# A change to a kernel

A Trainium2 kernel in raw Bass. Each change is traced through the code before it is run; then its result is given, and at the end why.

## The inputs

From the reference program:

~~~python
D_MODEL = 1024
BATCH = 1
SEQ = 256
DEPTH = 2
GRID_W = 64
CTX_LEN = 256
HEAD_DIM = 64
N_SLOTS = D_MODEL // HEAD_DIM
CONV_CH = D_MODEL // 2
CONV_W = 3
NA_HEADS = N_SLOTS // 2
NA_ROWS = 8
NA_COLS = 16
SWA_HEADS = N_SLOTS // 2
SWA_KV_HEADS = max(1, SWA_HEADS // 4)
SWA_WINDOW = 128
BLOCK = 128
DIFF_HEADS = N_SLOTS // 4
D_FF = 256 * math.ceil(8 * D_MODEL / 3 / 256)
N_EXPERTS = 8
TOP_K = 2
D_FF_EXPERT = D_FF // 2
ROPE_THETA = 10000.0
EPS = 1e-6
NEG = -1e30
N_EVEN = (DEPTH + 1) // 2
N_ODD = DEPTH // 2
NA_W = NA_HEADS * HEAD_DIM
EV_Q = 3 * CONV_CH + NA_W
EV_KV = 2 * NA_W
EV_OUT = CONV_CH + NA_W
C_Q = SWA_HEADS * HEAD_DIM
C_KV = SWA_KV_HEADS * HEAD_DIM
D_QK = DIFF_HEADS * 2 * HEAD_DIM
D_V = DIFF_HEADS * 2 * HEAD_DIM
OD_Q = C_Q + D_QK
OD_KV = 2 * C_KV + D_QK + D_V
OD_OUT = C_Q + D_V
DEPTH_2 = 1
A_HEAD_DIM = 64
A_HEADS_PER_GROUP = 4
A_GROUPS = ((128, 1), (512, 4), (2048, 16))
A_HEADS = A_HEADS_PER_GROUP * len(A_GROUPS)
B_HEADS = 8
B_NOPE = 64
def setup_inputs(seed=0):
    out = dict(first_inputs(seed))
    for name, value in second_inputs(seed + 1).items():
        if name != "x":
            out[name + "_2"] = value
    return out
def setup_inputs(seed=0):
    import zlib
    import numpy as np
    out = dict(_drawn_inputs(seed))
    spreads = {}
    factors = {'ev_q_g': 8.0,
     'ev_k_g': 8.0,
     'ev_rpb': 8.0,
     'od_cq_g': 8.0,
     'od_ck_g': 8.0,
     'od_sink': 8.0,
     'od_dq_g': 8.0,
     'od_dk_g': 5.448,
     'od_lam_q1': 3.032,
     'od_lam_k2': 5.406,
     'b_gate_2': 8.0,
     'mla_q_norm_2': 3.251,
     'od_subln_g': 3.112}
    for name, (base, spread) in spreads.items():
        noise = np.random.default_rng([zlib.crc32(name.encode()), seed]).standard_normal(out[name].shape)
        drawn = base * np.exp(spread * noise) if base else spread * noise
        out[name] = jnp.asarray(drawn.astype(out[name].dtype))
    for name, factor in factors.items():
        out[name] = (out[name] * factor).astype(out[name].dtype)
    return out
~~~

## The kernel

This version passes the check below. Parts that the changes do not touch are left out, as marked.

~~~python
import math
from contextlib import ExitStack
import numpy as np
import concourse.bass as bass
from concourse import mybir
F32 = mybir.dt.float32
R32 = mybir.dt.float32r
U32 = mybir.dt.uint32
I32 = mybir.dt.int32
ALU = mybir.AluOpType
ACT = mybir.ActivationFunctionType
AX = mybir.AxisListType
D = 1024
# ... lines 14 to 16 left out
KT = D // 128
(IDN, SEL, ROPC, ROPS, RAC, RAS, RMC, RMS, COLM, IOT, REV, NCORE) = (
    0, 128, 384, 448, 512, 528, 544, 576, 608, 672, 680, 808)
IOTS, UPPER, ONES, NMOE = 0, 128, 256, 384
SWAM, DILM, NCONST = NCORE + NMOE, NCORE + NMOE + 512, NCORE + NMOE + 2048
# ... lines 22 to 58 left out
    col = np.arange(64)
    c0 = np.clip(col - 8, 0, 48)
# ... lines 61 to 81 left out
class Queue:
# ... lines 83 to 85 left out
    def __call__(self, fn, *waits, dma=None):
        t = Tok(self.name)
        self.cur.append((self.wanted(waits), fn, t, dma))
# ... lines 89 to 91 left out
    def wanted(self, waits):
        ws, todo = [], list(waits)
# ... lines 94 to 116 left out
    def last(self):
        return self.done
    def number(self, sem):
        n = 0
        for _, _, t, dma in walk(self.items):
# ... lines 122 to 124 left out
    def emit(self, eng, flag, items=None, seen=None):
        seen = {} if seen is None else seen
        for x in self.items if items is None else items:
# ... lines 128 to 130 left out
            if isinstance(x, Branch):
                steps = {}
                for _, _, t, dma in walk(x.items):
                    sm, v, by = (dma[0], dma[1], 16) if dma else (t.sem, t.val, 1)
# ... lines 135 to 160 left out
        self.items, self.waits = [], waits
# ... lines 162 to 167 left out
class Slot:
    def __init__(self, ap, sem=None):
        self.ap, self.sem, self.n, self._free, self.held = ap, sem, 0, [], False
    @property
    def free(self):
        return self._free
    @free.setter
    def free(self, toks):
        self._free, self.held = toks, False
class Ring:
    def __init__(self, slots):
        self.slots, self.at = slots, 0
    def take(self, hold=True):
        s = self.slots[self.at % len(self.slots)]
        self.at += 1
        assert not (hold and s.held)
        s.held = hold
        return s
# ... lines 186 to 189 left out
def _build(nc, ctx, I, cst_d, scr_d, out_d, stage):
    def sb(name, cols, dt=F32):
        return ctx.enter_context(nc.sbuf_tensor(name, [128, cols], dt))
    def sem(name):
        return ctx.enter_context(nc.semaphore(name))
    pe, act, dve, pool, sp = (Queue(n) for n in ("pe", "act", "dve", "pool", "sp"))
    engines = {"pe": pe, "act": act, "dve": dve, "pool": pool, "sp": sp}
    def dma(q, out, in_, s, count, *waits):
        q(lambda e: e.dma_start(out, in_).then_inc(s, 16), *waits, dma=(s, count))
        d = Tok("dma")
        d.sem, d.val = s, count
        return d
    def fence():
        return [q.last() for q in (pe, act, dve, pool)]
    open_phases = []
    def finish(flag=None):
        while open_phases:
            open_phases[-1].close()
        return _finish(nc, ctx, engines, h_t, hready, out_d, s_out, dma, sem, flag)
    cst = sb("cst", NCORE)
    ident = cst[:, IDN:IDN + 128]
    H = sb("H", 4 * D)
# ... lines 212 to 218 stand in the diff
    GBC = sb("GBC", 2048)
    SM = sb("SM", 320)
    EXPO = sb("EXPO", 2)
    growring = Ring([Slot(ctx.enter_context(nc.sbuf_tensor(f"GROW{i}", [5, 512], F32)), sem(f"s_grow{i}")) for i in range(2)])
    PS = [Slot(ctx.enter_context(nc.psum_tensor(f"ps{i}", [128, 512], F32))) for i in range(8)]
# ... lines 224 to 227 left out
    ring8 = Ring(PS)
# ... lines 229 to 233 left out
    s_bias = sem("s_bias")
# ... lines 235 to 237 left out
    class Phase:
        count = 0
        def __init__(self):
            self.stack = ExitStack()
            open_phases.append(self)
            Phase.count += 1
            self.name = f"ph{Phase.count}_"
            self.n = 0
        def __call__(self, cols, dt=F32, parts=128):
            self.n += 1
            return self.stack.enter_context(nc.sbuf_tensor(f"{self.name}{self.n}", [parts, cols], dt))[:, :]
        def pair(self, cols):
            return self(cols, R32), self(cols, R32)
        def slots(self, n, cols, dt=F32):
            return Ring([Slot(self(cols, dt)) for _ in range(n)])
# ... lines 253 to 272 stand in the diff
        return x.rearrange("p (k n) -> p k n", k=k)
    ahead = []
    def wload(src, k, n):
        s, p = rawring.take(), pairring.take()
# ... lines 277 to 279 left out
        t = dma(sp, v3(raw, k), src.rearrange("(k p) n -> p k n", p=128), s.sem, s.n, s.free)
        free = list(p.free)
# ... lines 282 to 285 left out
        s.free = [a, d]
# ... lines 287 to 289 left out
    def parts(src, dst, *waits):
        hi, lo = dst
        a = act(lambda e: e.activation(hi, src, ACT.Copy), *waits)
        d = dve(lambda e: e.tensor_tensor(lo, src, hi.bitcast(F32), ALU.subtract), a, *waits)
        return [a, d]
    def sub(x, *idx):
        return tuple(y[idx] for y in x)
    def mm3(out, L, R, start, stop, *waits):
# ... lines 298 to 301 left out
    def mm(out, lhsT, rhs, start, stop, *waits):
        return pe(lambda e: e.matmul(out, lhsT, rhs, start=start, stop=stop), *waits)
# ... lines 304 to 308 left out
    def ts(q, out, a, s1, op0, s2, op1, *waits):
        if op1 is None:
            return q(lambda e: e.tensor_scalar(out, a, s1, None, op0), *waits)
        return q(lambda e: e.tensor_scalar(out, a, s1, s2, op0, op1), *waits)
    def stt(out, a, s, b, op0, op1, *waits):
        return dve(lambda e: e.scalar_tensor_tensor(out=out, in0=a, scalar=s, in1=b, op0=op0, op1=op1), *waits)
    def af(out, in_, func, *waits, bias=None, scale=None, accum=None):
        kw = {}
        if bias is not None:
            kw["bias"] = bias
        if scale is not None:
            kw["scale"] = scale
        if accum is not None:
            kw["accum_out"] = accum
        return act(lambda e: e.activation(out, in_, func, **kw), *waits)
    def copy(q, out, in_, *waits):
        if q is act:
            return af(out, in_, ACT.Copy, *waits)
        return q(lambda e: e.tensor_copy(out, in_), *waits)
    turn = [0]
# ... lines 329 to 334 stand in the diff
    def load(q, out, in_, s, cell):
        cell[0] += 16
        return dma(q, out, in_, s, cell[0])
# ... lines 338 to 341 left out
    at = 0
    vec_loads = []
    for name, src, n in (
        ("c", I["c"][0], 8), ("cc", I["c_ctx"], 8), ("n1a", I["norm1_g"][0], 8), ("n1b", I["norm1_g"][1], 8),
        ("n2a", I["norm2_g"][0], 8), ("n2b", I["norm2_g"][1], 8), ("mixpre", I["norm_mix_pre_2"], 8),
        ("mlppre", I["norm_mlp_pre_2"], 8), ("conv", I["ev_conv_w"][0].rearrange("a b -> (a b)"), 12),
        ("qn", I["mla_q_norm_2"], 4), ("kvn", I["mla_kv_norm_2"], 2), ("sub", I["od_subln_g"][0], 1),
    ):
# ... lines 350 to 359 left out
    for n, (o, i_) in enumerate(vec_loads):
# ... lines 361 to 371 left out
    b0.free = [t_vt]
    sg = af(SM[:, 24:40], VT[:, 0:16], ACT.Silu, t_vt)
    t_st = parts(SM[:, 24:40].rearrange("p (v k) -> p k v", v=2), (STQ[:, :, 0:2], STQ[:, :, 2:4]), sg)
    def col(name, k=0):
        return VT[:, rows[name] + k:rows[name] + k + 1]
    modring = Ring(PS[5:6])
    def modulation(l, part, dst, banks, nv=2, rows=False, free=None):
        out, st = {}, {}
        def product(half, kh):
            at = part * D + half * 512
            w, tw, s = wload(I["ada_w"][l, kh * 512:kh * 512 + 512, at:at + 512], 4, 512)
            if kh == 0:
                st["b"] = modring.take()
                g = st["g"] = growring.take()
                g.n += 16
                st["bias"] = dma(pool, g.ap[4:5, :], I["ada_b"][l:l + 1, at:at + 512], g.sem, g.n, list(g.free))
            b = st["b"]
            for k in range(4):
                for i in range(2):
                    t = mm(b.ap[0:4, :], STQ[:, kh * 4 + k, :], w[i][:, k, :], kh + k + i == 0,
                           kh + k + i == 5, tw, t_st, b.free)
            s.free = [t]
            if kh == 1:
                g = st["g"]
                r = copy(dve, g.ap[0:4, :], b.ap[0:4, :], t, list(g.free))
                b.free = [r]
                st[half] = (g, [r, st["bias"]])
        def spread(half):
            g, ready = st[half]
# ... lines 401 to 420 left out
        return [lambda: product(0, 0), lambda: product(0, 1), third, lambda: product(1, 1), lambda: spread(1)], out
    SS = SM[:, 40:72]
    nss = [0]
# ... lines 424 to 442 stand in the diff
            b = ring6.take()
            for k in range(k0, k0 + 2):
                for t in range(2):
# ... lines 446 to 467 stand in the diff
        return ((lambda k: sc[:, 2 * k + v:2 * k + v + 1]), (lambda k: sh[:, 2 * k + v:2 * k + v + 1]), [t] + tok)
    def head_norm(src, nh, hd, dst, ready, ss, sq, *waits):
        w = nh * hd
        a = af(sq[:, 0:w], src, ACT.Square, ready, *waits)
# ... lines 472 to 474 left out
        t2 = tt(dve, dst.rearrange("p (h d) -> p h d", d=hd), src.rearrange("p (h d) -> p h d", d=hd),
                ss[:, 0:nh].rearrange("p (h o) -> p h o", o=1).broadcast_to([128, nh, hd]), ALU.mult, r, *waits)
        return t2
    def attention(units, P, PT, after, filler=()):
        filler = list(filler)
        n = len(units)
        ps, pts = Ring([Slot(p) for p in P]), Ring([Slot(p) for p in PT])
        per = -(-len(filler) // max(n, 1)) if filler else 0
        def scores(u):
            u["P"] = []
            for i, (qs, keys) in enumerate(u["qk"]):
                b = ring5.take()
# ... lines 487 to 493 stand in the diff
                tot = at
                at = 0
                for kap, kn, mask in keys:
                    if mask is not None and not u.get("skew"):
# ... lines 498 to 547 left out
    def residual(dst, ps, g, tmp, *waits):
        t = tt(dve, tmp, ps, g, ALU.mult, *waits)
        t2 = tt(pool, dst, dst, tmp, ALU.add, t, *waits)
        return t, t2
    def proj(x, nt, K, src, n, ready, banks, last=True):
        bs = [banks.take() for _ in range(nt)]
        kc = 2048 // n
        for k0 in range(0, K, kc):
            m = min(kc, K - k0)
# ... lines 557 to 566 stand in the diff
    def feat(x, src, f0, m, ntok, ready, banks):
        w, tw, s = wload(src[:, f0 * 128:(f0 + m) * 128], KT, m * 128)
        per = 512 // ntok
        res = []
        for j in range(m):
            if j % per == 0:
                b = banks.take()
            o = (j % per) * ntok
            for k in range(KT):
                p = mm3(b.ap[:, o:o + ntok], sub(w, slice(None), k, slice(j * 128, (j + 1) * 128)),
                        sub(x, slice(None), k, slice(0, ntok)), k == 0, k == KT - 1, tw, ready, b.free)
            if j % per == per - 1 or j == m - 1:
                res.append((b, p))
        s.free = [p]
        return res
    hready = [t_h] * 4
    def out_proj(w_src, yT, yready, nt, gate, gtok, tmps, tmpfree):
        ends = [None] * nt
        for half in range(2):
            for t, (b, p) in enumerate(proj(yT, nt, KT, w_src[:, half * 512:half * 512 + 512], 512, yready, ring6)):
                tm = tmps[(half * nt + t) % len(tmps)]
                g = gate[:, (t // 2) * D + half * 512:(t // 2) * D + half * 512 + 512]
                t1, t2 = residual(h_t[t][:, half * 512:half * 512 + 512], b.ap[:, :], g, tm.ap, p, gtok, tm.free,
                                  tmpfree, hready[t])
                b.free = [t1]
                tm.free = [t2]
# ... lines 593 to 622 stand in the diff
    for i in range(2):
        for rr in range(2):
            for h in range(8):
# ... lines 626 to 642 stand in the diff
    def turn_all():
        while turns:
            turns.pop(0)()
    def turn_qk(which, t, xq, n_):
# ... lines 647 to 664 stand in the diff
            xq, ss, sq = xqr.take(), ssn.take(), sqr.take()
            n_ = head_norm(b.ap[:, :], 8, 64, xq.ap, p, ss.ap, sq.ap, xq.free, ss.free, sq.free, f0)
            b.free = [n_]
            ss.free = [n_]
# ... lines 669 to 685 stand in the diff
            bu.free = [e2]
            cv3 = CV.rearrange("p (s t) -> p s t", s=2)
            e3 = ts(dve, cv3, CU3[:, :, 0:256], VT[:, rows["conv"] + j:rows["conv"] + j + 1], ALU.mult, None, None,
# ... lines 689 to 697 left out
    f1 = fence()
    LA.close()
    LB = Phase()
    YNT = v3(LB.pair(2048), 4)
    P = [LB(512) for _ in range(4)]
# ... lines 703 to 708 stand in the diff
    fill = st_g1 + st_a + st_b
    NEGM, DEN = SM[:, 144:176], SM[:, 176:208]
    units = []
    y_ready = []
    def finish_tile(bank, den, tok, nh, hd, yslot, dstT, at, *waits):
# ... lines 714 to 717 left out
        bank.free = [e]
        return to_T(yslot, e, nh * hd // 128, dstT, at, *waits)
    def to_T(yslot, e, nchunk, dst, at, *waits):
# ... lines 721 to 723 left out
        yslot.free = [t]
        src = b.ap[:, 0:nchunk * 128].rearrange("p (c t) -> p c t", c=nchunk)
        r = parts(src, sub(dst, slice(None), slice(0, nchunk), slice(at, at + 128)), t, *waits)
        b.free = r
        return r
    for t in range(4):
        ob = oring.take(False)
# ... lines 731 to 743 stand in the diff
                if h == 7:
                    y_ready.append(finish_tile(ob, DEN[:, t * 8:t * 8 + 8], tok, 8, 64, yn_slots[t % 2],
                                               YNT, t * 128, f1))
            units.append(dict(skew=True, qk=[(q, keys)], v=v, o=ob.ap[:, h * 64:(h + 1) * 64], neg=[NEGM[:, n_:n_ + 1]],
                              den=[DEN[:, n_:n_ + 1]], pre=[qk_done, t_bm], done=done,
                              ofree=(lambda ob=ob, h=h: ob.free if h == 0 else None)))
    attention(units, P, PTb, f1, fill)
# ... lines 751 to 756 stand in the diff
    dep = [r_sh2["t"], r_sc2["t"]]
    f3 = fence()
    LB.close()
    L0.close()
    LF = Phase()
    AT4 = v3(LF.pair(4096), KT)
    LX = Phase()
    XS, TM = LX.slots(2, 1024), LX.slots(3, 512)
    gr = [mod_group("n2a", sh2, sc2, v, dep) for v in range(2)]
    a_ready = norm_T(h_t[0:2], hready[0:2], XS, TM, gr[0], AT4, 0, f3) + \
        norm_T(h_t[2:4], hready[2:4], XS, TM, gr[1], AT4, 256, f3)
    f4 = fence()
    LX.close()
    HID = v3(LF.pair(11 * 512), 11)
# ... lines 771 to 777 stand in the diff
    st3, r_sh2 = modulation(1, 3, sh2b, ring7)
    st4, r_sc2 = modulation(1, 4, sc2b, ring7)
    fill += st + st2 + st3 + st4
# ... lines 781 to 783 left out
    for blk in range(2):
        hid_ready = [None] * 11
        for f0_ in range(0, 11, 2):
# ... lines 787 to 791 left out
            for j in range(m):
                sl, th = SIL.take(), THD.take()
                e1 = af(sl.ap, r1[j][0].ap[:, :], ACT.Silu, r1[j][1], sl.free, f4)
# ... lines 795 to 802 left out
        for half in range(2):
            res = proj([sub(HID, slice(None), k) for k in range(11)], 4, 11,
                       I["ffn_w2"][0, blk * 1408:(blk + 1) * 1408, half * 512:half * 512 + 512], 512, hid_ready, ring7)
            for t, (b, p) in enumerate(res):
                tm = TMPS[t]
# ... lines 808 to 820 left out
    f5 = fence()
# ... lines 822 to 825 left out
    sh1, sc1, sh2, sc2 = sh1b, sc1b, sh2b, sc2b
    f5 = fence()
    LF.close()
# ... lines 829 to 840 stand in the diff
        dma(act, GAIN[:, i * 64:(i + 1) * 64], I[nm].broadcast_to([128, 64]), s_l1, c_l1[0], f5)
    for i, nm in enumerate(("od_lam_q1", "od_lam_k1", "od_lam_q2", "od_lam_k2")):
        c_l1[0] += 16
        dma(act, LV[:, i * 64:(i + 1) * 64], I[nm].broadcast_to([128, 64]), s_l1, c_l1[0], f5)
# ... lines 845 to 847 left out
    dma(act, SNK, I["od_sink"].broadcast_to([128, 8]), s_l1, c_l1[0], f5)
    c_l1[0] += 16
    t_l1 = dma(act, MSK, cst_d[:, SWAM:SWAM + 512], s_l1, c_l1[0], f5)
    LX = Phase()
# ... lines 852 to 859 stand in the diff
    sinv = cst[:, ROPS:ROPS + 64].rearrange("p (i q f) -> p i q f", i=2, q=2)
    GN = GAIN.rearrange("p (g q h f) -> p g q h f", g=4, q=2, h=2)
    for g in range(4):
        sc = 0.125 if g in (0, 2) else 1.0
# ... lines 864 to 870 left out
    t = dve(lambda e: e.tensor_reduce(LM[:, 0:2], LP.rearrange("p (a b) -> p a b", a=2), AX.X, ALU.add), t, dve.last())
    t = af(LM[:, 2:4], LM[:, 0:2], ACT.Exp, t, f5)
    t = tt(dve, LM[:, 4:5], LM[:, 2:3], LM[:, 3:4], ALU.subtract, t)
    t_lam = ts(dve, LM[:, 4:5], LM[:, 4:5], LAM_INIT, ALU.add, None, None, t)
# ... lines 875 to 883 stand in the diff
    SQ = Ring([Slot(A3(512)) for _ in range(2)])
    qk_done = []
    def rope(x, g, i, nh, dst, tmp, ready, *waits):
# ... lines 887 to 889 left out
        a = tt(dve, dst.rearrange("p (h f) -> p h f", h=nh), x.rearrange("p (h f) -> p h f", h=nh), tc, ALU.mult,
               ready, t_tab, *waits)
        for r_ in range(2):
            tsv = TS5[:, g, i, :, r_, :].rearrange("p (o q) f -> p o q f", o=1).broadcast_to([128, nh, 2, 16])
            b = tt(pool, t4[:, :, :, r_, :], x4[:, :, :, 1 - r_, :], tsv, ALU.mult, ready, t_tab, *waits)
        return tt(dve, dst, dst, tmp, ALU.add, a, b)
    def qkv_unit(b, at, w, g, t, p, dst3, dup):
        nh = w // 64
        xn, xr, xt, sq, ss = XN.take(), XR.take(), XT.take(), SQ.take(), ssn.take()
        n_ = head_norm(b.ap[:, at:at + w], nh, 64, xn.ap[:, 0:w], p, ss.ap, sq.ap, xn.free, ss.free, sq.free, f6)
        ss.free = sq.free = [n_]
# ... lines 901 to 908 left out
        xn.free = [r]
        nc_ = w // 128
        if dup:
# ... lines 912 to 915 left out
            nc_ = nh
        src = xr.ap[:, 128:384] if dup else xr.ap
        def later():
            b2 = ring8.take()
# ... lines 920 to 928 stand in the diff
    for c0, w_, kind in ((0, 512, "cq"), (512, 512, "dq"), (1024, 256, "ckv"), (1280, 512, "dk"), (1792, 512, "dv")):
        res = proj(AT4, 2 if kind in ("cq", "dq") else 4, KT, I["od_w_in"][0, :, c0:c0 + w_], w_, a_ready, ring8)
# ... lines 931 to 949 left out
    P = [XN.slots[0].ap, XN.slots[1].ap, XR.slots[0].ap, XR.slots[1].ap, XR.slots[3].ap, TC, TS]
# ... lines 951 to 955 left out
    for t in range(2):
        ob = oring.take(False)
# ... lines 958 to 966 stand in the diff
                if h == 7:
                    r = slice(t * 8, t * 8 + 8)
                    a = tt(dve, RD[:, r], SNK, NEGM[:, r], ALU.add, tok)
# ... lines 970 to 977 left out
    for t in range(2):
        ob = oring.take(False)
        for h in range(4):
# ... lines 981 to 987 stand in the diff
                if h == 3:
                    ys = yn_slots[t % 2]
                    ss, sq = ssn.take(), dslots[0]
# ... lines 991 to 996 left out
            units.append(dict(qk=qk, v=v, o=ob.ap[:, h * 128:(h + 1) * 128],
                              neg=[NEGM[:, n_:n_ + 1], NEGM[:, n_ + 1:n_ + 2]],
                              den=[DEN[:, n_:n_ + 1], DEN[:, n_ + 1:n_ + 2]], dd=DEN[:, n_:n_ + 2],
                              rd=RD[:, n_:n_ + 2], lam=LM[:, 4:5], diff=True, pre=[qk_done, t_lam, t_sub], done=done,
# ... lines 1001 to 1007 stand in the diff
    f9 = fence()
    A3.close()
    M = Phase()
    XSP = [M.pair(1024) for _ in range(2)]
    CM = M(NMOE)
    GATE, SELM, RANK = M(16), M(16), M(16)
    RW = M(64).rearrange("p (k e) -> p k e", k=KT)
    LG, MX, IX = M(16), M(16), M(16)
    IXu, FLG = M(16, U32), M(2, I32)
    MACC = [M(1024) for _ in range(2)]
# ... lines 1018 to 1020 left out
    LX = Phase()
    XS = LX.slots(2, 1024)
    XT32 = LX(2048).rearrange("p (k t) -> p k t", k=KT)
    dep = [r_sh2["t"], r_sc2["t"]]
    sc_, sh_, gt = mod_group("n2b", sh2, sc2, 0, dep)
    x_ready = []
    for t in range(2):
        ss = SS[:, t:t + 1]
# ... lines 1029 to 1033 left out
    a_ready = []
    for k0 in range(0, KT, 2):
# ... lines 1036 to 1043 left out
        b.free = [e]
# ... lines 1045 to 1051 left out
    b.free = [e]
    iot = cst[:, IOT:IOT + 8]
    gate_t = []
    for t in range(2):
# ... lines 1056 to 1070 left out
        b2 = stt(SELM[:, r], iot, IX[:, t * 8 + 1:t * 8 + 2], SELM[:, r], ALU.is_equal, ALU.add, b1)
# ... lines 1072 to 1083 left out
    b.free = [t_rank, m]
    f10 = fence()
    LX.close()
    PM = [v3(M(1024, R32), 8) for _ in range(2)]
    XG = v3(M.pair(1024), KT)
    TMG = M.slots(2, 512)
    SIL, HD = M.slots(2, 512), M.slots(2, 512)
# ... lines 1091 to 1097 stand in the diff
    onehot = {}
    def make_onehot(base, free):
        for ex in range(8):
            for t in range(2):
                c = t * 8 + ex
                src = CM[:, IOTS:IOTS + 128]
# ... lines 1104 to 1112 left out
    def gather(ex):
        b = ring8.take()
        for t in range(2):
            p = tr(b.ap[:, t * 128:(t + 1) * 128], PM[t][:, ex, :].bitcast(F32), onehot[ex, t], b.free)
        pt = ptr.take()
        e = copy(act, pt.ap, b.ap[:, 0:256], p, pt.free, f10)
        b.free = [e]
        toks = []
        for kb in range(2):
            b = ring8.take()
            for j in range(4):
                k = kb * 4 + j
                for t in range(2):
                    for i in (1, 0):
                        p = mm(b.ap[:, j * 128:(j + 1) * 128], XSP[t][i][:, k * 128:(k + 1) * 128], PM[t][:, ex, :],
                               t == 0 and i == 1, t == 1 and i == 0, b.free, x_ready, onehot[ex, t])
            tm = TMG.take()
            for j in range(4):
                k = kb * 4 + j
                o_, i_ = tm.ap[:, j * 128:(j + 1) * 128], b.ap[:, j * 128:(j + 1) * 128]
                if kb == 0:
                    a = ts(dve, o_, i_, sc_(k), ALU.mult, sh_(k), ALU.add, p, gt, tm.free, f10)
                else:
                    a = af(o_, i_, ACT.Identity, p, gt, tm.free, f10, scale=sc_(k), bias=sh_(k))
            b.free = [a]
            w_ = parts(v3(tm.ap, 4), sub(XG, slice(None), slice(kb * 4, kb * 4 + 4)), a, XGf)
            tm.free = w_
            toks.append(w_)
        return pt, e, toks
    def hidden(ex, f0_, fw, ready):
        b1, b3 = ring8.take(), ring8.take()
        for k0 in (0, 4):
# ... lines 1145 to 1153 left out
        e1 = af(sl.ap[:, 0:fw], b1.ap[:, 0:fw], ACT.Silu, p1, sl.free, f10)
        b1.free = [e1]
        e2 = tt(dve, hd.ap[:, 0:fw], sl.ap[:, 0:fw], b3.ap[:, 0:fw], ALU.mult, e1, p, hd.free, f10)
        b3.free = [e2]
        sl.free = [e2]
# ... lines 1159 to 1164 left out
        hd.free = [p]
        r = parts(b.ap[:, 0:fw].rearrange("p (k n) -> p k n", k=n),
                  sub(HT, slice(None), slice(f0_ // 128, f0_ // 128 + n)), p, HTf)
        b.free = r
        return r
    def scatter(ex, pt, pte, yr):
        for t in range(2):
            for half in range(2):
# ... lines 1173 to 1176 left out
                dst = MACC[t][:, hs]
# ... lines 1178 to 1184 left out
        pt.free = [p]
        YPf[:] = [p]
    CH = ((0, 512), (512, 512), (1024, 384))
    def experts():
        nxt = gather(0)
        late = None
        for ex in range(8):
            pt, pte, ready = nxt
            hs_ = [hidden(ex, *CH[0], ready)]
            if late:
                scatter(*late)
            hs_.append(hidden(ex, *CH[1], ready))
            rd = [turn_hidden(hs_[0][0], hs_[0][1], *CH[0])]
# ... lines 1198 to 1203 stand in the diff
                w, tw, s_ = wload(I["moe_w2"][0, ex, k0 * 128:(k0 + m_) * 128, :], m_, 1024)
                for k in range(k0, k0 + m_):
                    for half in range(2):
                        p = mm3(yb[half].ap[:, :], sub(HT, slice(None), k),
                                sub(w, slice(None), k - k0, slice(half * 512, half * 512 + 512)), k == 0, k == 10, tw,
                                rd, yb[half].free)
# ... lines 1210 to 1217 stand in the diff
                r = parts(yb[half].ap[:, :], sub(YP, slice(None), slice(half * 512, half * 512 + 512)), p, YPf)
                yb[half].free = r
                yr.append(r)
# ... lines 1221 to 1236 left out
        hready[t] = tt(dve, h_t[t], h_t[t], MACC[t], ALU.add, a, hready[t])
    f11 = fence()
# ... lines 1239 to 1242 left out
    S = Phase()
# ... lines 1244 to 1247 left out
    GA = [S(2048) for _ in range(2)]
    QA = v3(S(6 * 256), 6)
    KA = v3(S(6 * 256), 6)
    VA = v3(S(2 * 768), 2)
    QCT = v3(S.pair(4 * 256), 4)
    KCT = v3(S.pair(2 * 256), 2)
    KPE = S(64)
# ... lines 1255 to 1260 stand in the diff
    XS, TM = LX.slots(2, 1024), LX.slots(3, 512)
    a_ready = norm_T(h_t[0:2], hready[0:2], XS, TM, ((lambda k: col("mixpre", k)), None, [t_vt]), AT2, 0, f11)
    f12 = fence()
    LX.close()
    qk_done = []
    for n in range(6):
        res = proj(AT2, 2, KT, I["w_in_2"][:, n * 384:(n + 1) * 384], 384, a_ready, ring8)
        turn_all()
        for t, (b, p) in enumerate(res):
# ... lines 1270 to 1275 left out
            sc = 0.125 if n < 2 else 1.0
# ... lines 1277 to 1302 left out
    for c0, w_, wr, nm, dst in ((2304, 512, 512, "qn", QCT), (2816, 288, 256, "kvn", KCT)):
# ... lines 1304 to 1340 left out
        rt.free = [r]
# ... lines 1342 to 1356 left out
    SC = Phase()
    MSK = SC(1536)
    P = [SC(256) for _ in range(4)]
    PTb = [SC(256) for _ in range(2)]
    YA = [Slot(SC(256)) for _ in range(2)]
    QM, KM = v3(SC(2048), 8), v3(SC(2048), 8)
# ... lines 1363 to 1462 left out
        rt.free = rtb.free = [r]
        kpe = KPE[:, t * 32:(t + 1) * 32].rearrange("p (o f) -> p o f", o=1).broadcast_to([128, 8, 32])
        kr = copy(pool, k4[:, :, 64:96], kpe, t_kpe[t], f14, kfree)
        for x_, dst, dep_ in ((x4, QM, [r]), (k4, KM, [es, kr])):
# ... lines 1467 to 1500 left out
    for nm, x, k_, rdy, off in (("w_o_a_2", OAT, 2, ya_ready, 0), ("w_o_b_2", OBT, 4, yb_ready, 1024)):
# ... lines 1502 to 1512 left out
    for t in range(2):
        for kb in range(2):
            b = ring8.take()
            for j in range(4):
                k = kb * 4 + j
                tp = tr(b.ap[:, j * 128:(j + 1) * 128], GA[t][:, k * 128:(k + 1) * 128], e1s[t, kb], b.free)
# ... lines 1519 to 1522 left out
    def post_norm(ybufs, yready, gain, gtok, junk):
        res = []
        a = None
        for t in range(2):
            ss = SS[:, t:t + 1]
# ... lines 1528 to 1537 left out
    for half in range(2):
        for t, (b, p) in enumerate(proj(mixT, 2, KT, I["w_out_2"][:, half * 512:half * 512 + 512], 512, m_ready, ring8)):
            e = copy(either(), YO[t][:, half * 512:half * 512 + 512], b.ap[:, :], p, f17)
            b.free = [e]
            yr[t].append(e)
# ... lines 1543 to 1548 stand in the diff
    S.close()
    T = Phase()
    PG2 = T(1024)
# ... lines 1552 to 1554 left out
    LX = Phase()
    XS, TM = LX.slots(2, 1024), LX.slots(3, 512)
    a_ready = norm_T(h_t[0:2], hready[0:2], XS, TM, ((lambda k: col("mlppre", k)), None, [t_vt]), AT2, 0, f18)
    f19 = fence()
# ... lines 1559 to 1565 stand in the diff
    for f0_ in range(0, 32, 2):
        for b, p in feat(AT2, I["w_ff1_2"], f0_, 2, 256, a_ready, ring4):
            r, q = RL.take(), RL.take()
# ... lines 1569 to 1576 left out
    for k0 in range(0, 32, 2):
        w, tw, s = wload(I["w_ff2_2"][k0 * 128:(k0 + 2) * 128, :], 2, 1024)
# ... lines 1579 to 1588 left out
        s.free = [p]
    hready[0:2] = post_norm(YO, yr, PG2, t_pg, JK)
    return finish(FLG[0:1, 0:1])
def _finish(nc, ctx, engines, h_t, hready, out_d, s_out, dma, sem, flag):
    sp = engines["sp"]
    for t in range(2):
        last = dma(sp, out_d[0, t * 128:(t + 1) * 128, :], h_t[t], s_out, 16 * (t + 1), hready[t])
# ... lines 1596 to 1615 left out
def kernel(**inputs):
# ... lines 1617 to 1628 left out
    out_d = nc.dram_tensor("out_0", (1, 256, D), F32, kind="ExternalOutput").ap()
# ... lines 1630 to 1633 left out
~~~

## The check

Each version is built for the chip and then run in the instruction-level simulator with its race detector on. The run must end, and the outputs must be finite and agree with the reference within bounds. A version can fail by a data race, a semaphore race, a deadlock, NaN or inf, wrong values, a read of memory that it has not written, or a refusal by the build. The simulator fills memory that was never written with NaN and refuses most reads of bytes that still belong to an earlier tile.

## Change 1, to the kernel above

~~~diff
--- before.py
+++ after.py
@@ -212,7 +212,7 @@
     h_t = [H[:, t * D:(t + 1) * D] for t in range(4)]
     rawring = Ring([Slot(sb(f"raw{i}", 2048), sem(f"s_raw{i}")) for i in range(2)])
     more_raws = [Slot(None, sem(f"s_more{i}")) for i in range(3)]
-    pairring = Ring([Slot((sb(f"whi{i}", 2048, R32), sb(f"wlo{i}", 2048, R32))) for i in range(3)])
+    pairring = Ring([Slot((sb(f"whi{i}", 2048, R32), sb(f"wlo{i}", 2048, R32))) for i in range(2)])
     VT = sb("VT", 256)
     MODT = sb("MODT", 128)
     STQ = sb("STQ", 32, R32)[:, :].rearrange("p (k v) -> p k v", v=4)
@@ -253,20 +253,20 @@
         def close(self):
             open_phases.remove(self)
             self.stack.close()
-    def more_slots(phase, n, m, free):
-        for x in more_raws[:n]:
-            x.ap = phase(2048)
+    def more_slots(raws, pairs, free):
+        for x, ap in zip(more_raws, raws):
+            x.ap = ap
             x.free = list(free)
             rawring.slots.append(x)
-        for _ in range(m):
-            x = Slot(phase.pair(2048))
+        for ap in pairs:
+            x = Slot(ap)
             x.free = list(free)
             pairring.slots.append(x)
         del ahead[:]
     def fewer_slots():
         del rawring.slots[2:]
-        del pairring.slots[3:]
-        del ahead[3 - 1:]
+        del pairring.slots[2:]
+        del ahead[:]
     def v3(x, k):
         if isinstance(x, tuple):
             return tuple(v3(y, k) for y in x)
@@ -329,6 +329,22 @@
     def either():
         turn[0] += 1
         return act if turn[0] % 2 else dve
+    L0 = Phase()
+    QT3, KT3 = v3(L0.pair(2048), 4), v3(L0.pair(2048), 4)
+    V = L0(2048)
+    YC = v3(L0.pair(2048), 4)
+    BREV = (L0(2048), L0(2048))
+    LA = Phase()
+    AT4f = LA.pair(4096)
+    AT4 = v3(AT4f, KT)
+    XS = LA.slots(2, 1024)
+    TM = LA.slots(3, 512)
+    GC = LA(1024)
+    CUB = LA(516)
+    RP = GC[:, 0:128]
+    more_slots(BREV, [tuple(x[:, i * 2048:(i + 1) * 2048] for x in AT4f) for i in range(2)], [])
+    lent = rawring.slots[2:]
+    z_rp = pool(lambda e: e.memset(RP, 0.0))
     P0 = Phase()
     VR = P0(256)
     small = 0
@@ -424,19 +440,20 @@
     def rstd(ss, n, w, *waits):
         t = ts(dve, ss, ss, 1.0 / w, ALU.mult, EPS, ALU.add, *waits)
         return tt(pool, ss, ss, EXPO[:, 0:1].broadcast_to([128, n]) if n > 1 else EXPO[:, 0:1], ALU.pow, t, z_e)
-    def norm_T(tiles, ready, xs, tmps, group, out, col0, *waits):
+    def norm_x(tiles, ready, slots, at, *waits):
         toks = []
-        for t in range(2):
-            ss = SS[:, t:t + 1]
-            x = xs.take()
-            a = af(x.ap, tiles[t], ACT.Square, ready[t], *waits, x.free, ssf[t], accum=ss)
+        for t, x in enumerate(slots):
+            ss, f = SS[:, at + t:at + t + 1], ssf[at + t]
+            a = af(x.ap, tiles[t], ACT.Square, ready[t], *waits, x.free, list(f), accum=ss)
             r = rstd(ss, 1, D, a)
-            if t:
+            if t % 2:
                 r = af(x.ap, tiles[t], ACT.Copy, r, scale=ss)
             else:
                 r = ts(dve, x.ap, tiles[t], ss, ALU.mult, None, None, r)
-            ssf[t] = [r]
+            f[:] = [r]
             toks.append((x, r))
+        return toks
+    def norm_turn(toks, tmps, group, out, col0, *waits):
         res = []
         sc, sh, gt = group
         for k0 in range(0, KT, 2):
@@ -446,22 +463,30 @@
                     o = (k - k0) * 256 + t * 128
                     p = tr(b.ap[:, o:o + 128], toks[t][0].ap[:, k * 128:(k + 1) * 128], toks[t][1], b.free)
             tm = tmps.take()
+            free = list(tm.free)
             fr = []
             for k in range(k0, k0 + 2):
                 i_ = b.ap[:, (k - k0) * 256:(k - k0) * 256 + 256]
                 o_ = tm.ap[:, (k - k0) * 256:(k - k0) * 256 + 256]
-                if sh is None:
-                    fr.append(ts(dve, o_, i_, sc(k), ALU.mult, None, None, p, gt, tm.free, *waits))
+                if k % 2:
+                    kw = {} if sh is None else {"bias": sh(k)}
+                    fr.append(af(o_, i_, ACT.Copy if sh is None else ACT.Identity, p, gt, free, *waits, scale=sc(k),
+                                 **kw))
+                elif sh is None:
+                    fr.append(ts(dve, o_, i_, sc(k), ALU.mult, None, None, p, gt, free, *waits))
                 else:
-                    fr.append(ts(dve, o_, i_, sc(k), ALU.mult, sh(k), ALU.add, p, gt, tm.free, *waits))
-            b.free = [fr[-1]]
+                    fr.append(ts(dve, o_, i_, sc(k), ALU.mult, sh(k), ALU.add, p, gt, free, *waits))
+            b.free = fr
             e = parts(v3(tm.ap, 2), sub(out, slice(None), slice(k0, k0 + 2), slice(col0, col0 + 256)), fr, *waits)
             tm.free = e
             res.append(e)
         for t in range(2):
             toks[t][0].free = [p]
         return res
-    ssf = [[], []]
+    def norm_T(tiles, ready, xs, tmps, group, out, col0, *waits):
+        return norm_turn(norm_x(tiles, ready, [xs.take() for _ in range(2)], 0, *waits), tmps, group, out, col0,
+                         *waits)
+    ssf = [[] for _ in range(4)]
     def mod_group(name, sh, sc, v, tok):
         s3 = sc.rearrange("p (k v) -> p k v", v=2)[:, :, v]
         t = stt(s3, s3, 1.0, VT[:, rows[name]:rows[name] + 8], ALU.add, ALU.mult, tok, t_vt)
@@ -487,7 +512,8 @@
                 at = 0
                 for kap, kn, mask in keys:
                     by_pe = mask is not None and u.get("skew")
-                    s = mm(b.ap[:, at:at + kn], qs, kap, True, not by_pe, u["pre"], b.free)
+                    product = mm3 if isinstance(kap, tuple) else mm
+                    s = product(b.ap[:, at:at + kn], qs, kap, True, not by_pe, u["pre"], b.free)
                     if by_pe:
                         s = mm(b.ap[:, at:at + kn], cst[:, REV:REV + 128], mask, False, True, u["pre"])
                     at += kn
@@ -557,10 +583,11 @@
             w, tw, s = wload(src[k0 * 128:(k0 + m) * 128, :], m, n)
             ends = []
             for t in range(nt):
+                rdy = ready[t // 2] if isinstance(ready, dict) else ready
                 for k in range(k0, k0 + m):
                     xk = x[k] if isinstance(x, list) else sub(x, slice(None), k)
                     p = mm3(bs[t].ap[:, 0:n], sub(xk, slice(None), slice(t * 128, (t + 1) * 128)),
-                            sub(w, slice(None), k - k0), k == 0, last and k == K - 1, tw, ready, bs[t].free)
+                            sub(w, slice(None), k - k0), k == 0, last and k == K - 1, tw, rdy, bs[t].free)
                 ends.append(p)
             s.free = [p]
         return list(zip(bs, ends))
@@ -593,30 +620,14 @@
                 ends[t] = t2
         for t in range(nt):
             hready[t] = ends[t]
+    xns = norm_x(h_t, hready, [Slot(V[:, i * 1024:(i + 1) * 1024]) for i in range(2)] + XS.slots, 0)
     sh1, sc1, sh2, sc2, sh1b, sc1b, sh2b, sc2b = (MODT[:, i * 16:(i + 1) * 16] for i in range(8))
     st, r_sh1 = modulation(0, 0, sh1, ring5)
     st2, r_sc1 = modulation(0, 1, sc1, ring5)
     for f in st + st2:
         f()
-    fz = fence()
+    fewer_slots()
     P0.close()
-    L0 = Phase()
-    QT, KTT, V = L0(2048), L0(2048), L0(2048)
-    YC = v3(L0.pair(2048), 4)
-    BREV = (L0(2048), L0(2048))
-    LA = Phase()
-    AT4 = v3(LA.pair(4096), KT)
-    XS = LA.slots(2, 1024)
-    TM = LA.slots(3, 512)
-    GC = LA(1024)
-    CUB = LA(516)
-    RP = GC[:, 0:128]
-    dep = [r_sh1["t"], r_sc1["t"]]
-    g0 = mod_group("n1a", sh1, sc1, 0, dep)
-    g1 = mod_group("n1a", sh1, sc1, 1, dep)
-    a_ready = norm_T(h_t[0:2], hready[0:2], XS, TM, g0, AT4, 0, fz) + \
-        norm_T(h_t[2:4], hready[2:4], XS, TM, g1, AT4, 256, fz)
-    z_rp = pool(lambda e: e.memset(RP, 0.0), fz)
     t_rp = dma(pool, RP[0:120, 48:79], I["ev_rpb"][0].rearrange("h r c -> (h r) c"), s_scr, 16, z_rp)
     t_sc = dma(pool, scr_d[:, :], RP[0:120, :], s_scr, 32, t_rp)
     nb = 0
@@ -626,17 +637,22 @@
                 src = bass.AP(tensor=scr_d.tensor, offset=(h * 15 + 7 - 2 * i - rr) * 128,
                               ap=[[1, 64], [128, 4], [1, 64]])
                 nb += 16
-                t_bias = dma(pool, BREV[i][rr * 64:rr * 64 + 64, h * 256:h * 256 + 256]
-                             .rearrange("p (j c) -> p j c", j=4), src, s_bias, nb, t_sc, fz)
+                t_bias = dma(sp, BREV[i][rr * 64:rr * 64 + 64, h * 256:h * 256 + 256]
+                             .rearrange("p (j c) -> p j c", j=4), src, s_bias, nb, t_sc, lent[i].free)
     for i in range(2):
         bv = BREV[i].rearrange("p (g c) -> p g c", c=64)
         t_bm = tt(pool, bv, bv, cst[:, COLM:COLM + 64].rearrange("p (o c) -> p o c", o=1).broadcast_to([128, 32, 64]),
                   ALU.add, t_bias, t_cst, *([t_bm] if i else []))
-    f0 = fence()
+    z_cu = pool(lambda e: e.memset(CUB, 0.0))
+    dep = [r_sh1["t"], r_sc1["t"]]
+    g0 = mod_group("n1a", sh1, sc1, 0, dep)
+    g1 = mod_group("n1a", sh1, sc1, 1, dep)
+    a_ready = {0: norm_turn(xns[0:2], TM, g0, AT4, 0), 1: norm_turn(xns[2:4], TM, g1, AT4, 256)}
+    a_all = [a_ready[0], a_ready[1]]
+    f0 = [q.last() for q in (pe, act, dve)]
     xqr = Ring([Slot(x.ap[:, i * 512:(i + 1) * 512]) for x in XS.slots for i in range(2)])
     sqr = Ring([Slot(TM.slots[i].ap) for i in range(2)])
     ssn = Ring([Slot(SM[:, 80 + 8 * i:88 + 8 * i]) for i in range(8)])
-    QT3, KT3 = (x.rearrange("p (c t) -> p c t", c=4) for x in (QT, KTT))
     V3 = V.rearrange("p (t f) -> p t f", t=4)
     qk_done = []
     turns = []
@@ -647,18 +663,18 @@
         b2 = ring8.take()
         for c in range(4):
             tp = tr(b2.ap[:, c * 128:(c + 1) * 128], xq.ap[:, c * 128:(c + 1) * 128], n_, b2.free)
-        xq.free = [tp]
-        dst = (QT3, KT3)[which][:, :, t * 128:(t + 1) * 128]
-        src = b2.ap[:, :].rearrange("p (c t) -> p c t", c=4)
-        e = ts(dve, dst, src, col(("ev_q_g", "ev_k_g")[which]), ALU.mult, 0.125 if which == 0 else 1.0, ALU.mult, tp)
+        dst = sub((QT3, KT3)[which], slice(None), slice(None), slice(t * 128, (t + 1) * 128))
+        e = ts(dve, xq.ap, b2.ap[:, :], col(("ev_q_g", "ev_k_g")[which]), ALU.mult, 0.125 if which == 0 else 1.0,
+               ALU.mult, tp)
         b2.free = [e]
+        e = xq.free = parts(v3(xq.ap, 4), dst, e)
         qk_done.append(e)
     for which in range(3):
         res = proj(AT4, 4, KT, I["ev_w_in"][0, :, 1536 + which * 512:2048 + which * 512], 512, a_ready, ring8)
         turn_all()
         for t, (b, p) in enumerate(res):
             if which == 2:
-                e = copy(either(), V3[:, t, :], b.ap[:, :], p, fz)
+                e = copy(either(), V3[:, t, :], b.ap[:, :], p, f0)
                 b.free = [e]
                 qk_done.append(e)
                 continue
@@ -669,17 +685,16 @@
             sq.free = [n_]
             turns.append(lambda which=which, t=t, xq=xq, n_=n_: turn_qk(which, t, xq, n_))
     conv_done = []
-    z_cu = pool(lambda e: e.memset(CUB, 0.0), f0)
     CU3 = CUB.rearrange("p (s t) -> p s t", s=2)
     cvfree = [list(x.free) for x in sqr.slots] + [[]]
     gcf = [[], []]
     for jj in range(2):
-        ps = [feat(AT4, I["ev_w_in"][0, :, c0:c0 + 512], 2 * jj, 2, 512, a_ready, ring8) for c0 in (512, 1024, 0)]
+        ps = [feat(AT4, I["ev_w_in"][0, :, c0:c0 + 512], 2 * jj, 2, 512, a_all, ring8) for c0 in (512, 1024, 0)]
         for j in (2 * jj, 2 * jj + 1):
             (bc, pc), (bu, pu), (bg, pg) = (x[j % 2] for x in ps)
             g = GC[:, (j % 2) * 512:(j % 2 + 1) * 512]
             CV = TM.slots[j % 3].ap
-            e1 = copy(act, g, bc.ap[:, :], pc, f0, gcf[j % 2])
+            e1 = copy(act, g, bc.ap[:, :], pc, f0, t_sc, gcf[j % 2])
             bc.free = [e1]
             e2 = tt(dve, CU3[:, :, 1:257], g.rearrange("p (s t) -> p s t", s=2),
                     bu.ap[:, :].rearrange("p (s t) -> p s t", s=2), ALU.mult, e1, pu, z_cu, gcf)
@@ -703,6 +718,7 @@
     PTb = [LB(512) for _ in range(2)]
     yn_slots = [Slot(LB(512)) for _ in range(2)]
     TMPS = [Slot(LB(512)) for _ in range(4)]
+    more_slots([LB(2048)], [], f1)
     st_g1, r_g1 = modulation(0, 2, GBC, ring5, rows=True)
     st_a, r_sh2 = modulation(0, 3, sh2, ring5)
     st_b, r_sc2 = modulation(0, 4, sc2, ring5)
@@ -731,13 +747,14 @@
         ofree = list(ob.free)
         for h in range(8):
             c, o = h // 2, (h % 2) * 64
-            q = QT3[o:o + 64, c, t * 128:(t + 1) * 128]
+            rows_ = slice(o, o + 64)
+            q = sub(QT3, rows_, c, slice(t * 128, (t + 1) * 128))
             if t < 2:
-                keys = [(KT3[o:o + 64, c, 0:256], 256, BREV[t][:, h * 256:h * 256 + 256]),
-                        (KT3[o:o + 64, c, 256:512], 256, None)]
+                keys = [(sub(KT3, rows_, c, slice(0, 256)), 256, BREV[t][:, h * 256:h * 256 + 256]),
+                        (sub(KT3, rows_, c, slice(256, 512)), 256, None)]
                 v = [V3[:, j, h * 64:(h + 1) * 64] for j in range(4)]
             else:
-                keys = [(KT3[o:o + 64, c, 256:512], 256, None)]
+                keys = [(sub(KT3, rows_, c, slice(256, 512)), 256, None)]
                 v = [V3[:, j, h * 64:(h + 1) * 64] for j in (2, 3)]
             n_ = t * 8 + h
             def done(tok, t=t, h=h, ob=ob):
@@ -751,6 +768,7 @@
     f2 = fence()
     out_proj(I["ev_w_out"][0], [sub(YC, slice(None), k) for k in range(4)] + [sub(YNT, slice(None), k) for k in range(4)],
              [conv_done, y_ready], 4, GBC, [r_g1["t"]], TMPS, f2)
+    fewer_slots()
     f3 = fence()
     if stage == 1:
         return finish()
@@ -771,7 +789,7 @@
     SIL, THD = LF.slots(3, 512), LF.slots(3, 512)
     TMPS = [Slot(LF(512)) for _ in range(4)]
     hfree = f4
-    more_slots(LF, 1, 0, f4)
+    more_slots([LF(2048)], [LF.pair(2048)], f4)
     fill, r_g2 = modulation(0, 5, GBC, ring7, rows=True, free=f3)
     st, r_sh1 = modulation(1, 0, sh1b, ring7)
     st2, r_sc1 = modulation(1, 1, sc1b, ring7)
@@ -829,12 +847,12 @@
     A3 = Phase()
     MSK, GAIN, LV, SNK, SUBG = A3(512), A3(256), A3(256), A3(8), A3(128)
     TC, TS, LM, LP = A3(4 * 128), A3(4 * 128), A3(8), A3(128)
-    CQT, DQT, DKT = A3(1024), A3(1024), A3(2048)
-    CKT = A3(1024)
+    CQ3, DQ3, DK3, CK3 = (v3(A3.pair(n), k) for n, k in ((1024, 4), (1024, 4), (2048, 4), (1024, 2)))
     CV = A3(4 * 128).rearrange("p (t f) -> p t f", t=4)
     DV = A3(2048).rearrange("p (t f) -> p t f", t=4)
-    YT = v3(A3.pair(2048), KT)
-    AT4 = v3(A3.pair(4096), KT)
+    AT4f = A3.pair(4096)
+    AT4 = v3(AT4f, KT)
+    YT = v3(tuple(x[:, 0:2048] for x in AT4f), KT)
     c_l1 = [0]
     for i, nm in enumerate(("od_cq_g", "od_ck_g", "od_dq_g", "od_dk_g")):
         c_l1[0] += 16
@@ -852,8 +870,8 @@
     XS, TM = LX.slots(2, 1024), LX.slots(3, 512)
     dep = [r_sh1["t"], r_sc1["t"]]
     gr = [mod_group("n1b", sh1, sc1, v, dep) for v in range(2)]
-    a_ready = norm_T(h_t[0:2], hready[0:2], XS, TM, gr[0], AT4, 0, f5) + \
-        norm_T(h_t[2:4], hready[2:4], XS, TM, gr[1], AT4, 256, f5)
+    a_ready = {0: norm_T(h_t[0:2], hready[0:2], XS, TM, gr[0], AT4, 0, f5),
+               1: norm_T(h_t[2:4], hready[2:4], XS, TM, gr[1], AT4, 256, f5)}
     TC5 = TC.rearrange("p (g i q h f) -> p g i q h f", g=4, i=2, q=2, h=2)
     TS5 = TS.rearrange("p (g i q h f) -> p g i q h f", g=4, i=2, q=2, h=2)
     cosv = cst[:, ROPC:ROPC + 64].rearrange("p (i q f) -> p i q f", i=2, q=2)
@@ -875,9 +893,6 @@
     t_sub = ts(dve, SUBG, SUBG, 1.0 - LAM_INIT, ALU.mult, None, None, t_l1)
     f6 = fence()
     LX.close()
-    CQ3, DQ3 = (x.rearrange("p (c t) -> p c t", c=4) for x in (CQT, DQT))
-    DK3 = DKT.rearrange("p (c t) -> p c t", c=4)
-    CK3 = CKT.rearrange("p (c t) -> p c t", c=2)
     XN = Ring([Slot(A3(512)) for _ in range(2)])
     XR = Ring([Slot(A3(512)) for _ in range(4)])
     XT = Ring([Slot(A3(512)) for _ in range(2)])
@@ -920,9 +935,9 @@
             for c in range(nc_):
                 tp = tr(b2.ap[:, c * 128:(c + 1) * 128], src[:, c * 128:(c + 1) * 128], r, b2.free)
             xr.free = [tp]
-            e = copy(either(), dst3[:, 0:nc_, t * 128:(t + 1) * 128],
-                     b2.ap[:, 0:nc_ * 128].rearrange("p (c t) -> p c t", c=nc_), tp, f6)
-            b2.free = [e]
+            e = parts(v3(b2.ap[:, 0:nc_ * 128], nc_),
+                      sub(dst3, slice(None), slice(0, nc_), slice(t * 128, (t + 1) * 128)), tp, f6)
+            b2.free = e
             qk_done.append(e)
         turns.append(later)
         return n_
@@ -958,9 +973,10 @@
         for h in range(8):
             o = (h % 2) * 64
             kv = h // 4
-            q = CQ3[o:o + 64, h // 2, t * 128:(t + 1) * 128]
-            keys = [(CK3[o:o + 64, kv, 0:256], 256, MSK[:, t * 256:t * 256 + 256]),
-                    (CK3[o:o + 64, kv, 256:512], 256, None)]
+            rows_ = slice(o, o + 64)
+            q = sub(CQ3, rows_, h // 2, slice(t * 128, (t + 1) * 128))
+            keys = [(sub(CK3, rows_, kv, slice(0, 256)), 256, MSK[:, t * 256:t * 256 + 256]),
+                    (sub(CK3, rows_, kv, slice(256, 512)), 256, None)]
             v = [CV[:, j, kv * 64:(kv + 1) * 64] for j in range(4)]
             n_ = t * 8 + h
             def done(tok, t=t, h=h, ob=ob):
@@ -981,7 +997,8 @@
             qk = []
             for i in range(2):
                 o = i * 64
-                qk.append((DQ3[o:o + 64, h, t * 128:(t + 1) * 128], [(DK3[o:o + 64, h, 0:512], 512, None)]))
+                qk.append((sub(DQ3, slice(o, o + 64), h, slice(t * 128, (t + 1) * 128)),
+                           [(sub(DK3, slice(o, o + 64), h, slice(0, 512)), 512, None)]))
             v = [DV[:, j, h * 128:(h + 1) * 128] for j in range(4)]
             n_ = 16 + t * 8 + h * 2
             def done(tok, t=t, h=h, ob=ob):
@@ -1001,7 +1018,7 @@
                               ofree=(lambda ob=ob, h=h: ob.free if h == 0 else None)))
     attention(units, P, PTb, f7, fill)
     f8 = fence()
-    TMPS = [Slot(CQT[:, i * 512:(i + 1) * 512]) for i in range(2)] + [Slot(DQT[:, i * 512:(i + 1) * 512]) for i in range(2)]
+    TMPS = [Slot(x) for x in P[:4]]
     out_proj(I["od_w_out"][0], YT, y_ready, 2, G1BC, [r_g1["t"]], TMPS, f8)
     if stage == 3:
         return finish()
@@ -1091,7 +1108,7 @@
     HT = v3(M.pair(1408), 11)
     PT = [Slot(M(256, R32)) for _ in range(2)]
     YP = M.pair(1024)
-    more_slots(M, 3, 0, f10)
+    more_slots([M(2048) for _ in range(3)], [M.pair(2048)], f10)
     XGf, HTf, YPf = [f10], [f10], [f10]
     ptr = Ring(PT)
     macc = [[None, None], [None, None]]
@@ -1198,6 +1215,8 @@
             hs_.append(hidden(ex, *CH[2], ready))
             XGf[:] = [hs_[2][2]]
             rd.append(turn_hidden(hs_[1][0], hs_[1][1], *CH[1]))
+            if ex < 7:
+                nxt = gather(ex + 1)
             yb = [ring8.take() for _ in range(2)]
             for k0 in range(0, 11, 2):
                 m_ = min(2, 11 - k0)
@@ -1210,8 +1229,6 @@
                 s_.free = [p]
                 if k0 == 0:
                     rd.append(turn_hidden(hs_[2][0], hs_[2][1], *CH[2]))
-                if k0 == 4 and ex < 7:
-                    nxt = gather(ex + 1)
             HTf[:] = [p]
             yr = []
             for half in range(2):
@@ -1255,6 +1272,7 @@
     XR = S.slots(3, 512)
     RT = S.slots(2, 384)
     SQ = S.slots(2, 512)
+    more_slots([], [S.pair(2048)], f11)
     SA = Phase()
     AT2 = v3(SA.pair(2048), KT)
     LX = Phase()
@@ -1543,6 +1561,7 @@
     hready[0:2] = post_norm(YO, yr, PG, t_b2, JUNK)
     if stage == 5:
         return finish(FLG[0:1, 0:1])
+    fewer_slots()
     f18 = fence()
     SD.close()
     SB.close()
@@ -1559,7 +1578,7 @@
     LX.close()
     HID = v3(T.pair(32 * 256), 32)
     RL = T.slots(2, 512)
-    more_slots(T, 1, 0, f19)
+    more_slots([T(2048)], [T.pair(2048)], f19)
     YO = [T(1024) for _ in range(2)]
     JK = T(1024)
     hid_ready = []
~~~

### Trace

1. Hunks in order.
- `pairring` base goes from 3 to 2 pairs, and `more_slots`/`fewer_slots` take ready-made APs and clear `ahead`.
- L0 and LA open before P0. Q and K become pairs, BREV is lent as two raws, AT4f as two pairs, and RP is cleared early.
- `norm_T` splits into `norm_x` and `norm_turn`, odd k goes to ACT, and there are four `ssf` lists.
- `scores` picks `mm3` for tuples; `proj` accepts a dict.
- `fz` goes, BREV loads move to sp, CUB is cleared earlier, and `f0` drops pool.
- `turn_qk` scales into `xq.ap` and splits from there. GC waits `t_sc`.
- LB lends one raw. LF, M and T each lend raws and a pair; S lends a pair.
- A3: CQ3, DQ3, DK3 and CK3 are pairs, YT lies in AT4f, and TMPS uses `P[:4]`.
- MoE: `gather(ex + 1)` comes before `yb`. `fewer_slots()` is added after the first `out_proj` and before f18.

2. Space while P0 is open. Base bytes: cst 3232, H 16384, raws 16384, pairs 32768, VT 1024, MODT 512, STQ 128, GBC 8192, SM 1280, EXPO 8, GROW 4096, giving 84008. L0: 32768 + 8192 + 16384 + 16384 = 73728. LA: 32768 + 8192 + 6144 + 4096 + 2064 = 53264. VR: 1024. Total 212024. The Trainium skill's SBUF page gives about 208 KiB usable, about 212,800 bytes. That leaves about 800 for padding. The old peak without VR was 211000, so the printed sum fits, narrowly.

3. Other phases. LB: 16384 + 8192 + 4096 + 4096 + 8192 + 8192 = 49152, below LA. LF: 32768 + 45056 + 12288 + 8192 + 8192 + 16384 = 122880, with base 206888, equal to the old figure. A3 gains 20480 in Q/K pairs, but loses 16384 of YT and 16384 of base. M, S and T get back the 16384 that the base gave up.

4. Does AT4 get written while a lent pair is still read? The lent pairs are AT4f columns 0:2048 and 2048:4096 of both halves. `norm_turn` has no extra waits here. Its `fr` waits `gt`, which holds `dep = [r_sh1["t"], r_sc1["t"]]`. These come from the last `spread`, whose input copy waits the last product. The transposes `p` also follow every product matmul on PE, and the Trainium skill's TensorE page states that MATMULs start and complete in program order. `parts` waits `fr`, so the pair reads have ended.

5. BREV as raw slots. `lent = rawring.slots[2:]` captures slots 2 and 3, whose APs are BREV[0] and BREV[1]. Each bias load waits `t_sc, lent[i].free`, read after all products are queued; `s.free = [a, d]` holds the last conversions of that raw. The conversions waited on their own load. 2·2·8 = 32 loads raise `s_bias` to 512, and only the final total is awaited.

6. Could sp block? Its bias loads wait on two pool-queue DMAs (16, 32 on `s_scr`) that depend on `z_rp`, and on conversions whose loads precede them on sp. Pool then waits for bias at `t_bm`; every `rstd` of `norm_x` is already ahead on pool. No cycle appears.

7. `norm_x` over four tiles: slots are V[:, 0:1024], V[:, 1024:2048], XS0, XS1, and sums go to SS columns 0..3. Tile 0 normalises on DVE, tile 1 on ACT, tile 3 on ACT, each after pool's `rstd`. V is overwritten by `copy(either(), V3[:, t, :], ..., p, f0)`, and f0 includes pe after all transposes. XS and TM reuse waits the same f0; pool never touches them, so dropping pool loses nothing there.

8. `norm_turn` engines: k even DVE, k odd ACT, disjoint 256 columns. `free = list(tm.free)` is captured once, `b.free = fr` keeps both readers, `parts` waits both.

9. CUB and RP. CUB is fresh and `e2` waits `z_cu`. RP lies in GC[:, 0:128]; `e1` waits `t_sc`, which reads RP after `t_rp`. Both orders are explicit.

10. `turn_qk`: four transposes read `xq.ap`, `e` waits the last `tp`, then writes `xq.ap`; `parts(v3(xq.ap, 4), dst, e)` reads it. `xq.free` gets both readers. Four slots are taken for each of `which` 0 and 1, and `turn_all()` releases them before the next four, so the held assertion stays quiet.

11. Scores. `mm3` starts the region at 0:256, the mask product adds with start False, then 256:512 starts anew. The PSUM page says `first_mm` clears bits, not data, and group one has already ended. Q and K slices share partitions o:o+64. Lo and hi readiness is in `qk_done`; `wanted` keeps a todo list, and nested lists such as `y_ready` were already passed to it.

12. Dict readiness: tokens t // 2 cover columns 0:256 and 256:512, matching t * 128. `feat` gets `a_all`. Layer 1 passes the dict only to `proj` in printed code. The hidden lines 931 to 949 cannot be examined.

13. YT over AT4f columns 0:2048. AT4's readers are the projections before the attention; `attention(units, P, PTb, f7, fill)` starts at f7, whose definition is unprinted. Whether G1BC, PTb, `yn_slots` or `dslots` alias AT4 is also in left-out lines. No printed overlap exists. TMPS takes P[0..3], dead after f8, each 512 wide.

14. MoE order. At ex = 1, `scatter(*late)` frees PT slot 0 before `gather(2)` takes it; ex = 6 behaves alike. `XGf[:] = [hs_[2][2]]` is set before the gather, so XG waits the last hidden product. Gather frees its three banks, then `yb` takes two. `late` keeps the old `pt`.

15. Ring shrinkage. `hidden` has three pairs. Each LB, LF, M, T loan receives a fence, and LB's loan ends at `fewer_slots()` before `LB.close()`; S's loan ends before f18. Semaphore counts stay with `more_raws`. Ends of LF and M loans are in left-out lines that the earlier loans also required.

16. Forecast: nothing printed fails. The riskiest access is AT4 written over lent pairs, closed by `gt` and PE order; the residual risks are the margin of about 800 bytes and unprinted aliases of AT4.

Verdict before the run: it passes the check (chance of passing: 77 in 100).

### Result

The version failed with a data race.

~~~text
PsumBankConflict: PSUM bank conflict (core 0): Activation READ(ps1) and the earlier DVE READ(ps1) both use PSUM bank 1, partitions 0-31, and nothing orders them: the earlier instruction is DVE instruction #29 and engine Activation is only synchronized with DVE instructions through #27.
Prior Instruction I-16286 : DVE TensorScalarPtr wait:S[s_pe]>=13 out=[dt.float32@ph2_5_set:[[512, 128], [1, 256]]] in=[dt.float32@ps1_set:[[512, 128], [1, 256]], dt.float32@MODT_set+16:[[128, 128], [1, 1]], dt.float32@MODT_set:[[128, 128], [1, 1]]] op0=AluOpType.mult reverse0=False op1=AluOpType.add reverse1=False apply_transpose=False is_tensor_scalar_addr=False is_scalar_tensor_tensor=False is_tensor_tensor_scan=False negate_second_output=False  update:S[s_dve]++1
Current Instruction I-13535 : ACT Activation wait:S[s_pe]>=13 out=[dt.float32@ph2_5_set+256:[[512, 128], [1, 256]]] in=[dt.float32@ps1_set+256:[[512, 128], [1, 256]], dt.float32@MODT_set+2:[[128, 128], [1, 1]], dt.float32@MODT_set+18:[[128, 128], [1, 1]], 0] func=ActivationFunctionType.Identity  update:S[s_act]++1
~~~

## Trying a fix

The message names two reads of `ps1`, PSUM bank 1. DVE instruction #29 (`mult`, `add`) reads its first 256 columns into `ph2_5`; the ACT Identity reads `ps1_set+256` into `ph2_5_set+256`. Both printed instructions carry the wait for `s_pe` at 13. ACT has seen DVE only through #27. They are the k = 0 and k = 1 scalings of one bank in `norm_turn`, where `if k % 2:` sends the odd k to ACT. Step 8 checked the columns, but disjoint columns of one bank still conflict. The Trainium skill's PSUM page counts read against read. A repair can give each bank one reading engine or order the two reads. Choosing by `k0` does the former and keeps both engines in use; `gather` already chooses by `kb`. Printed `parts` calls are safe, since `d` waits `a`.

~~~diff
--- before.py
+++ after.py
@@ -469,5 +469,5 @@
                 i_ = b.ap[:, (k - k0) * 256:(k - k0) * 256 + 256]
                 o_ = tm.ap[:, (k - k0) * 256:(k - k0) * 256 + 256]
-                if k % 2:
+                if k0 % 4:
                     kw = {} if sh is None else {"bias": sh(k)}
                     fr.append(af(o_, i_, ACT.Copy if sh is None else ACT.Identity, p, gt, free, *waits, scale=sc(k),
~~~

Banks with `k0` 0 and 4 are now read by DVE alone, those with 2 and 6 by ACT alone. `b.free = fr` still guards reuse, `free` still guards `tm`, and `parts` waits `fr`. No space or count changes. The message came early, so later faults may still be hidden, also among left-out readers of shared banks. Chance of passing: 70 in 100.

The patched version passed the check.

The run confirms the cause and the cure. The race detector and the output check both pass, so the later faults that the forecast feared did not show; the patched version was not run on a chip. It keeps both engines in `norm_turn`, now by bank. No other printed place needs the same mend.

## Why change 1 failed

The rule that decides the case is that accesses by two engines to one bank × quadrant need an order, even for two reads of disjoint columns. Before the change both scalings were `ts(dve, ...)`, and one in-order engine kept them apart.

A chip can be harmed too, when the two reads overlap in time: the PSUM page cited above reports ScalarE reads against VectorE reads of one bank × quadrant, disjoint columns included, raising `PSUM_COLLISION` and mostly returning wrong data.

The trace in hindsight. Step 8 went wrong. It set down the decisive fact, "k even DVE, k odd ACT, disjoint 256 columns", and closed it by byte overlap and by the release list: "`b.free = fr` keeps both readers". That list orders only the bank's next user and does nothing between the two readers.

The printed code gives the test: `b` is one `[128, 512]` F32 tensor, a full 2 KiB bank, and the argument lists of `af` and `ts` contain no token of each other. `parts` shows the contrast, since its DVE read takes the ACT token `a`.

Step 16's "nothing printed fails" falls with step 8. The byte totals in steps 2 and 3 recount correctly, and the patched version passed with them.

To carry over. When a change splits the evacuation of one PSUM bank between ACT and VectorE, check that a token, or a chain of them, orders the two accesses wherever they touch the same 32-partition quadrant, even if both are reads of different columns; a release list naming both does not order them.
